# A change to a kernel

A Trainium2 kernel in raw Bass. Each change is traced through the code before it is run; then its result is given, and at the end why.

## The inputs

From the reference program:

~~~python
D_MODEL = 1024
BATCH = 1
SEQ = 256
DEPTH = 2
N_META = 16
N_HEADS = 16
N_KV_HEADS = 4
HEAD_DIM = 64
GROUP = N_HEADS // N_KV_HEADS
WINDOW = 128
BLOCK = 128
ATTN_SCALE = 1.0 / math.sqrt(HEAD_DIM)
Q_DIM = N_HEADS * HEAD_DIM
KV_DIM = N_KV_HEADS * HEAD_DIM
QKV_DIM = Q_DIM + 2 * KV_DIM
NEG_INF = -1e30
NUM_BUCKETS = 32
MAX_EXACT = NUM_BUCKETS // 2
MAX_DISTANCE = 128
RWKV_HEAD = 64
RWKV_HEADS = D_MODEL // RWKV_HEAD
D_DECAY_LORA = 64
D_AAA_LORA = 64
D_GATE_LORA = 160
GN_EPS = 64e-5
D_FF = int(round(8 * D_MODEL / 3 / 256)) * 256
N_EXPERTS = 8
TOP_K = 2
D_FF_EXPERT = 7 * D_MODEL // 2
ALPHA = (2 * DEPTH) ** 0.25
BETA = (8 * DEPTH) ** -0.25
LN_EPS = 1e-5
N_ATTN = (DEPTH + 1) // 2
N_RWKV = DEPTH // 2
kernel_name = "hybrid_swa_sink_rwkv7_moe_deepnorm"
~~~

The reference program's inputs, by name, type and shape:

~~~text
x: float32 [1, 256, 1024]
meta_tokens: float32 [16, 1024]
rel_bias: float32 [32, 16]
ln_mix_g: float32 [2, 1024]
ln_mix_b: float32 [2, 1024]
ln_ffn_g: float32 [2, 1024]
ln_ffn_b: float32 [2, 1024]
attn_w_qkv: float32 [1, 1024, 1536]
attn_b_qkv: float32 [1, 1536]
attn_sinks: float32 [1, 16]
attn_w_o: float32 [1, 1024, 1024]
rwkv_mu: float32 [1, 6, 1024]
rwkv_w0: float32 [1, 1024]
rwkv_w1: float32 [1, 1024, 64]
rwkv_w2: float32 [1, 64, 1024]
rwkv_a0: float32 [1, 1024]
rwkv_a1: float32 [1, 1024, 64]
rwkv_a2: float32 [1, 64, 1024]
rwkv_g1: float32 [1, 1024, 160]
rwkv_g2: float32 [1, 160, 1024]
rwkv_k_k: float32 [1, 1024]
rwkv_k_a: float32 [1, 1024]
rwkv_r_k: float32 [1, 16, 64]
rwkv_w_rkv: float32 [1, 3, 1024, 1024]
rwkv_lnx_g: float32 [1, 1024]
rwkv_lnx_b: float32 [1, 1024]
rwkv_w_o: float32 [1, 1024, 1024]
ffn_w_gu: float32 [1, 1024, 5632]
ffn_w_down: float32 [1, 2816, 1024]
moe_router: float32 [1, 1024, 8]
moe_w_gu: float32 [1, 8, 1024, 7168]
moe_w_down: float32 [1, 8, 3584, 1024]
~~~

## The kernel

This version passes the check below. Parts that the changes do not touch are left out, as marked.

~~~python
from contextlib import ExitStack
import numpy as np
import concourse.bass as bass
from concourse import mybir
from concourse.alu_op_type import AluOpType as ALU
F32, I32 = mybir.dt.float32, mybir.dt.int32
F32R = mybir.dt.float32r
ACT = mybir.ActivationFunctionType
AX = mybir.AxisListType
P = 128
D = 1024
KC = D // P
N_META, SEQ = 16, 256
T = N_META + SEQ
HEADS, KV_HEADS, HD = 16, 4, 64
WINDOW = 128
D_FF, D_FFE, EXPERTS = 2816, 3584, 8
FT, FTE = D_FF // P, D_FFE // P
ALPHA = 4 ** 0.25
LN_EPS, GN_EPS = 1e-5, 64e-5
DECAY = float(np.exp(-0.5))
NEG = -1e30
TILES = 16
SLOTS = 7
SL_QK, SL_V, SL_WO = 0, 5, 6
SL_GU = SL_WO + 4
SL_DN = SL_GU + FT
SL_RKV = SL_DN + FT * KC // TILES
SL_O2 = SL_RKV + 12
# ... lines 30 to 32 left out
Q_TILES = [(0, 96, 96), (96, 96, 192), (192, 80, 272)]
KN_AT = [0, 96, 288]
KN_ALL = 560
Q_MAX = 96
LINE = 2 * T - 1
CH = 64
N_CH = -(-T // CH)
LEVELS = [2, 4, 8, 16, 32]
VECS = ["g0", "b0", "g1", "b1", "g2", "b2", "g3", "b3", "mu_r", "mu_k", "mu_v", "mu_w", "mu_a", "mu_g",
        "w0", "a0", "k_k", "k_a", "r_k", "lnx_g", "lnx_b", "b_q"]
VCOL = {n: KC * i for i, n in enumerate(VECS)}
VCOL["b_k"] = KC * len(VECS)
N_VEC = KC * len(VECS) + 2
def recurrence_order():
    def halves(names, c, i=0):
        return [(x, c, i, g) for x in names for g in range(2)]
    parts = {}
    for c in range(N_CH):
# ... lines 51 to 53 left out
        for i in range(len(levels_of(c))):
            parts["level", c, i] = (halves(["u"], c, i) + [(x, c, i, g) for g in range(2) for x in ("tu", "tut")],
# ... lines 56 to 66 stand in the diff
        while state or ahead:
            if state:
# ... lines 69 to 73 left out
    return order, {x: n + 1 for n, x in enumerate(pe)}, {x: n + 1 for n, x in enumerate(dve)}
def tokens_of(c):
# ... lines 76 to 82 stand in the diff
CAP = 96
TOKENS = T - N_META
# ... lines 85 to 90 left out
LN_READY = 10
ARENA = 28800
SPARE = 2432
# ... lines 94 to 96 left out
MASKS = ["low2", "low2T", "upper_eq", "upper"] + [f"off{b}" for b in LEVELS] + ["eye64"]
def build(nc, A, OUT):
    ctx = ExitStack()
    with ctx:
        def sb(name, shape, dtype=F32):
            return ctx.enter_context(nc.sbuf_tensor(name, shape, dtype))
        def sem(name):
            return ctx.enter_context(nc.semaphore(name))
        ring = sb("ring", [P, SLOTS, TILES * P])
        h = sb("h", [P, KC, T])
        with nc.sbuf_tensor("z", [P, KC, T], F32) as z, nc.sbuf_tensor("sq", [P, KC, T], F32) as sq:
            pass
        z_r, sq_r = sb("z_rounded", [P, KC, T], F32R), sb("sq_rounded", [P, KC, T], F32R)
        rstd = sb("rstd", [P, T])
        eye = sb("eye", [P, P])
        ones_d = sb("ones_d", [P, P])
        same_head = sb("same_head", [P, P])
        mean_head = sb("mean_head", [P, P])
        vec = sb("vec", [P, N_VEC])
        wc = sb("wc", [P, KC, N_CH])
        flag = ctx.enter_context(nc.sbuf_tensor("flag", [P, 1], I32))
        with nc.sbuf_tensor("arena", [P, ARENA], F32) as arena, nc.sbuf_tensor("spare", [P, SPARE], F32) as spare:
            pass
        def rounded(name, start, shape):
            with ExitStack() as place:
                if start:
# ... lines 123 to 129 stand in the diff
            v = memory[:, start:start + n]
            if len(shape) == 1:
                return v
            names = "abcd"[:len(shape)]
            return v.rearrange(f"p ({' '.join(names)}) -> p {' '.join(names)}", **dict(zip(names, shape)))
        masks = carve(0, len(MASKS), CH, memory=spare)
        to_head = carve(len(MASKS) * CH, KC, HEADS, memory=spare)
        from_head = carve(len(MASKS) * CH + KC * HEADS, KC, P, memory=spare)[0:HEADS]
        def columns_of(l):
            return slice(N_META if l == 3 else 0, T)
        def v_of(name, m):
            return vec[:, VCOL[name] + m:VCOL[name] + m + 1]
        def v_all(name, n=T):
            return vec[:, VCOL[name]:VCOL[name] + KC].unsqueeze(2).broadcast_to([P, KC, n])
        qk = carve(0, 10, T)
        vn = carve(2720, 3, 256)
        bias = carve(3488, HEADS * KN_ALL)
        sb_ = carve(12448, 2, 2, T + 1)
        pr = carve(13540, 2, 2, T + 1)
        prT = carve(14632, 2, 2, 3, 96)
        o_hi = rounded("o_hi", 15784, [P, KC, T])
        o_lo = rounded("o_lo", 15784 + KC * T, [P, KC, T])
        line = carve(17960, 2 * LINE)
# ... lines 153 to 173 left out
        r_ = carve(0, KC, T)
        k_ = carve(2176, KC, T)
        v_ = carve(4352, KC, T)
        kk = carve(6528, KC, T)
        a_ = carve(8704, KC, T)
# ... lines 179 to 194 stand in the diff
        b_ra, k_ra, bk_nat = pair[0:2], pair[2:4], pair[4:6]
        mrb, ltm = [x[:, 0] for x in b_ra], [x[:, 1] for x in b_ra]
# ... lines 197 to 225 left out
        before = next_of(EXPERTS, EXPERTS)
# ... lines 227 to 241 left out
        hi_free, slab_used = sem("rounded_weights_used"), sem("slab_multiplied")
# ... lines 243 to 245 left out
        mix_hi_set, mix_split = sem("mix_rounded"), sem("mix_split")
# ... lines 247 to 251 left out
        x_hi_ps, x_lo_ps = sem("gathered_hi_in_psum"), sem("gathered_lo_in_psum")
        x_hi_kept, x_lo_kept = sem("gathered_hi_kept"), sem("gathered_lo_kept")
# ... lines 254 to 260 stand in the diff
        s_line_out = sem("bias_line_stored")
        s_bias = [sem(f"bias{t}_loaded") for t in range(len(Q_TILES))]
        s_ones = sem("ones_row_set")
        qkv_kept = sem("qkv_kept")
# ... lines 265 to 272 left out
        ln_dve = [sem(f"ln{i}_vector_steps") for i in range(4)]
        ln_act = [sem(f"ln{i}_scalar_steps") for i in range(4)]
# ... lines 275 to 281 stand in the diff
        gn_dve, gn_act, gn_pe = sem("gn_vector_steps"), sem("gn_scalar_steps"), sem("gn_sums")
# ... lines 283 to 320 left out
        def _(pool):
            pool.dma_start(bv[0:1, :], A["b_v"]).then_inc(s_bv, 16)
            pool.dma_start(sinks[:, :], A["sinks"].broadcast_to([P, HEADS])).then_inc(s_sinks, 16)
            pool.dma_start(vec[:, :], A["vecs"]).then_inc(s_const, 16)
            pool.dma_start(eye[:, :], A["squares"][:, 0:P]).then_inc(s_const, 16)
            pool.dma_start(ones_d[:, :], A["squares"][:, P:2 * P]).then_inc(s_const, 16)
            pool.dma_start(same_head[:, :], A["squares"][:, 2 * P:3 * P]).then_inc(s_const, 16)
            pool.dma_start(mean_head[:, :], A["squares"][:, 3 * P:4 * P]).then_inc(s_const, 16)
            pool.dma_start(masks[:, :, :], A["masks"]).then_inc(s_const, 16)
            pool.dma_start(to_head[:, :, :], A["to_head"]).then_inc(s_const, 16)
# ... lines 331 to 349 stand in the diff
            pool.dma_start(places, A["places"][:, 0:PASSES * CAP + P]).then_inc(s_router, 16)
            pool.dma_start(ones[:, :], A["places"][:, PASSES * CAP + P:]).then_inc(s_router, 16)
        @block.tensor
        def _(pe):
            def products(n, b, width, pieces, tokens_stay=False, before=None):
# ... lines 355 to 369 left out
            def linear(base, outs, chunks, x_hi, x_lo, ready, kept=None, before_out=0):
                for n in range(base, base + outs * chunks // TILES):
                    tiles = [divmod((n - base) * TILES + t, chunks) for t in range(TILES)]
                    def before(t):
                        m, k = tiles[t]
                        if k == 0 and kept is not None and m + before_out >= 8:
                            pe.wait_ge(kept, m + before_out - 7)
                        if m == 0:
                            pe.wait_ge(ready[0], ready[1] + k)
                    products(n, n % 2, P, [(t, x_hi(k), x_lo(k), PS[:, m, 0:T], k == 0, k == chunks - 1)
                                           for t, (m, k) in enumerate(tiles)], before=before)
# ... lines 381 to 402 left out
                def before(t):
                    m, k = 2 * n + t // 8, t % 8
                    if k == 0 and m >= 8:
                        pe.wait_ge(qkv_kept, m - 7)
                    if m == 0:
                        pe.wait_ge(h_split, k + 1)
# ... lines 409 to 422 left out
            def scores(u):
                t, m = units[u]
                q0, qn, kn = Q_TILES[t]
                if u >= 2:
# ... lines 427 to 433 stand in the diff
                kn = Q_TILES[units[u][0]][2]
                return [(i, min(P, kn - P * i)) for i in range(-(-kn // P))]
            def probs_times_values(u):
                t, m = units[u]
                qn = Q_TILES[t][1]
# ... lines 439 to 467 left out
            with pe.Fori(0, FT // 2) as j:
                for f in range(2):
                    def before(t):
                        if t == 0:
                            pe.wait_ge(gu_free, 2 * j + (f + 1))
                        if f == 0 and t < 8:
                            pe.wait_ge(h_split, KC + t + 1)
                    products(2 * j + (SL_GU + f), (SL_GU + f) % 2, P,
                             [(t, h_hi[:, t % 8, :], h_lo[:, t % 8, :], PS[:, 2 * f + t // 8, 0:T], t % 8 == 0, t % 8 == 7)
                              for t in range(TILES)], before=before)
# ... lines 478 to 508 stand in the diff
                    mm = pe.matmul(PS[:, m, 0:T], square, x(m), start=True, stop=True)
                mm.then_inc(done, 1)
            def head_rows(wait, value, done):
                pe.wait_ge(wait, value)
                for m in range(KC):
                    mm = pe.matmul(PS[0:HEADS, 0, 0:T], to_head[:, m, :], sq[:, m, :], start=m == 0, stop=m == KC - 1)
                mm.then_inc(done, 1)
            def rows_to_features(wait, value, done):
                pe.wait_ge(wait, value)
# ... lines 518 to 527 stand in the diff
                    for i, (lhsT, rhs) in enumerate(pairs):
# ... lines 529 to 531 left out
                mm.then_inc(c_pe, 1)
# ... lines 533 to 552 left out
            state = lambda m, p: st[64 * p:64 * p + 64, m, :]
# ... lines 554 to 560 stand in the diff
                if part == "first":
                    A, B, K, V = (by_feature(x, c) for x in (kk, a_, k_, v_))
# ... lines 563 to 587 left out
                elif part == "x":
                    pairs = [(by_token(mak[q], c, n), by_token(vnat[q], c, CH))]
                    if c:
                        pairs.append((by_feature(kk, c), state))
                    for g in range(2):
# ... lines 593 to 599 stand in the diff
                        dv(g, "xm", c)
                        dv(g, "t+", c, last)
                        per_head(g, 6, n, CH, (by_token(ttm[q], c, n), by_token(xm, c, CH)))
                elif part == "y":
                    pairs = [(by_token(sam, c, CH), by_token(mrb[q], c, n)),
                             (by_token(vnat[q], c, CH), by_token(mrk[q], c, n))]
                    if c:
# ... lines 607 to 614 stand in the diff
            head_sums(mean_head[:, :], lambda m: r_[:, m, :], c_dve, len(DV), gn_pe)
# ... lines 616 to 619 left out
            pe.wait_ge(ln_act[2], LN_READY + 7)
# ... lines 621 to 741 left out
        def _(act):
            def round_slab(n):
                act.wait_ge(loaded[n % SLOTS], 16 * (n // SLOTS + 1))
                if n >= 2:
                    act.wait_ge(hi_free, n - 1)
                    act.wait_ge(slab_taken, n - 1)
                act.activation(w_hi[:, n % 2, :], ring[:, n % SLOTS, :], ACT.Copy).then_inc(hi_set, 1)
# ... lines 749 to 763 left out
            for k in range(KC):
                act.activation(sq_r[:, k, :], h[:, k, :], ACT.Copy).then_inc(h_hi_set, 1)
# ... lines 766 to 768 left out
            for m in range(10):
                if m % 2 == 0:
# ... lines 771 to 777 stand in the diff
                n = min(P, T - P * t)
                act.activation(vn[0:n, t, :], PS[0:n, 2 + t, 0:256], ACT.Copy).then_inc(qkv_kept, 1)
            units = [(t, m) for t in range(3) for m in range(8)]
            def exps(u):
                q0, qn, kn = Q_TILES[units[u][0]]
                act.wait_ge(sc_dve, 4 * (u + 1))
                for p in range(2):
                    a = act.activation(pr[0:qn, u % 2, p, 0:kn + 1], sb_[0:qn, u % 2, p, 0:kn + 1], ACT.Exp,
                                       bias=negm[0:qn, u % 2, p:p + 1], accum_out=den[0:qn, u % 2, p:p + 1])
# ... lines 787 to 793 left out
            for u, (t, m) in enumerate(units):
                q0, qn, kn = Q_TILES[t]
                if u + 1 < len(units):
                    exps(u + 1)
                act.wait_ge(pT_ps, u + 1)
# ... lines 799 to 807 stand in the diff
            keep_out(len(units) - 1)
# ... lines 809 to 814 left out
            for f in range(FT):
# ... lines 816 to 819 left out
                act.activation(sg[:, :], PS[:, 2 * (f % 2), 0:T], ACT.Sigmoid).then_inc(dense_sig, 1)
                if f:
                    round_hidden(f - 1)
            round_hidden(FT - 1)
# ... lines 824 to 861 stand in the diff
            round_slab(SL_O2)
            act.wait_ge(gn_dve, 1)
            act.activation(sq[:, :, :], r_[:, :, 0:T], ACT.Square).then_inc(gn_act, 1)
            act.wait_ge(gn_dve, 2)
            act.activation(rstd[0:HEADS, :], rstd[0:HEADS, :], ACT.Sqrt).then_inc(gn_act, 1)
# ... lines 867 to 940 left out
        def _(dve):
# ... lines 942 to 944 left out
                def step(self, ins):
                    self.n = self.n + 1
                    ins.then_inc(self.s, 1)
                    dve.wait_ge(self.s, self.n)
                def mark(self, ins):
                    self.n = self.n + 1
                    ins.then_inc(self.s, 1)
            tt = lambda o, a, b, op=ALU.mult: dve.tensor_tensor(out=o, in0=a, in1=b, op=op)
            def split_slab(n):
                dve.wait_ge(hi_set, n + 1)
                if n >= 2:
                    dve.wait_ge(slab_used, n - 1)
                tt(w_lo[:, n % 2, :], ring[:, n % SLOTS, :], w_hi[:, n % 2, :].bitcast(F32), ALU.subtract)\
                    .then_inc(slab_taken, 1)
            def left(lo, x, hi, wait, value, done):
                dve.wait_ge(wait, value)
                tt(lo, x, hi.bitcast(F32), ALU.subtract).then_inc(done, 1)
# ... lines 962 to 1040 left out
            for f in range(FT):
# ... lines 1042 to 1045 left out
                tt(gu[:, :], sg[:, :], PS[:, 2 * (f % 2), 0:T]).then_inc(dense_gate, 1)
                dve.wait_ge(dense_gate, f + 1)
                tt(dh[:, f % 2, :], gu[:, :], PS[:, 2 * (f % 2) + 1, 0:T]).then_inc(gu_free, 1)
                if f:
                    split_hidden(f - 1)
# ... lines 1051 to 1126 stand in the diff
                ins.then_inc(c_dve, 1)
                steps.append(ins)
            def begin():
                if len(steps) > 1:
                    dve.wait_ge(c_dve, len(steps) - 1)
# ... lines 1132 to 1134 left out
            for part, c, *level in order:
# ... lines 1136 to 1173 left out
                elif part == "level":
                    both(None, otm, ltm[q], mask(f"off{LEVELS[i]}", n))
                    both("u", um, 0)
                    for g in range(2):
                        dve.wait_ge(c_pe, PT["tut", c, i, g])
# ... lines 1179 to 1191 stand in the diff
            dve.wait_ge(c_dve, len(DV))
            s = Steps(gn_dve)
            y = r_[:, :, :]
            dve.wait_ge(c_pe, len(PT))
# ... lines 1196 to 1346 left out
def slabs_of(tiles):
    n = tiles.shape[0] // TILES
    return tiles.reshape(n, TILES, P, P).transpose(0, 2, 1, 3).reshape(n, P, TILES * P)
def tiles_of(w):
    k, m = w.shape
    return w.reshape(k // P, P, m // P, P).transpose(2, 0, 1, 3).reshape(-1, P, P)
# ... lines 1353 to 1381 left out
    before = np.broadcast_to((np.arange(8)[None, :] < np.arange(8)[:, None]).astype(np.float32), (P, 8, 8))
# ... lines 1383 to 1386 left out
    to_head = np.zeros((P, KC, HEADS), np.float32)
    from_head = np.zeros((HEADS, KC, P), np.float32)
# ... lines 1389 to 1395 left out
def layout(x, meta_tokens, rel_bias, ln_mix_g, ln_mix_b, ln_ffn_g, ln_ffn_b, attn_w_qkv, attn_b_qkv, attn_sinks,
# ... lines 1397 to 1402 left out
    wq, wk, wv = wqkv[:, :D][:, feats], wqkv[:, D:D + 256], wqkv[:, D + 256:]
# ... lines 1404 to 1410 stand in the diff
        parts += [gate_up.reshape(GROUPS * SL_GROUP, P, TILES * P), down]
    vecs = [ln_mix_g[0], ln_mix_b[0], ln_ffn_g[0], ln_ffn_b[0], ln_mix_g[1], ln_mix_b[1], ln_ffn_g[1], ln_ffn_b[1],
# ... lines 1413 to 1421 stand in the diff
        "slabs": np.concatenate(parts, 0),
# ... lines 1423 to 1436 left out
    A = {n[3:]: nc.dram_tensor(n, a.shape, F32, kind="ExternalInput").ap() for n, a in arrays.items()}
# ... lines 1438 to 1441 left out
~~~

## The check

Each version is built for the chip and then run in the instruction-level simulator with its race detector on. The run must end, and the outputs must be finite and agree with the reference within bounds. A version can fail by a data race, a semaphore race, a deadlock, NaN or inf, wrong values, a read of memory that it has not written, or a refusal by the build. The simulator fills memory that was never written with NaN and refuses most reads of bytes that still belong to an earlier tile.

## Change 1, to the kernel above

~~~diff
--- before.py
+++ after.py
@@ -56,11 +56,12 @@
                                     halves(["otm", "um", "t+"], c, i))
         parts["x", c] = halves(["x"], c), halves(["xm"], c)
         parts["sa", c] = halves(["sa"], c), halves(["sam"], c)
-        parts["y", c] = halves(["y"], c), halves(["y"], c)
+        parts["y", c] = halves(["y"], c), halves(["y"], c) + halves(["bonus"], c)
+        parts["rk", c] = [], [("rk", c, 0, 0), ("rkr", c, 0, 0)]
         parts["s", c] = halves(["s"], c), halves(["st0", "st"], c)
     order = [("first", 0)] + [("level", 0, i) for i in range(len(levels_of(0)))]
     for c in range(N_CH):
-        state = [("x", c), ("sa", c), ("y", c)] + ([("s", c)] if c < N_CH - 1 else [])
+        state = [("x", c), ("rk", c), ("sa", c), ("y", c)] + ([("s", c)] if c < N_CH - 1 else [])
         ahead = []
         if c + 1 < N_CH:
             ahead = [("first", c + 1)] + [("level", c + 1, i) for i in range(len(levels_of(c + 1)))]
@@ -76,7 +77,12 @@
     return min(CH, T - CH * c)
 def levels_of(c):
     return [b for b in LEVELS if b < tokens_of(c)]
-PRE_KN, PRE_KK, PRE_SCAN, PRE_LAST = 8, 11, 6, 19
+PRE = {n: i + 1 for i, n in enumerate(["omk", "restart", "starts", "scan0", "scan1", "a_em", "k_em", "k", "sums",
+                                       "root", "kk0", "kk1", "kk2", "a", "kk_e1", "wc", "st"])}
+PRE_A = {n: i + 1 for i, n in enumerate(["e1", "em", "em_omk", "kk", "square", "sqrt"])}
+ITEMS = [("g", 0), ("g", 1)] + [x for m in range(KC) for x in
+                                [("w", m), ("a", m)] + ([("g", m + 2)] if m + 2 < KC else [])]
+R_BANK = [0, 1, 2, 3, 2, 3, 0, 1]
 GROUP = 512
 GROUPS = D_FFE // GROUP
 SL_GROUP = 4
@@ -123,7 +129,7 @@
                     place.enter_context(nc.sbuf_tensor(f"before_{name}", [P, start], F32R))
                 return place.enter_context(nc.sbuf_tensor(name, shape, F32R))
         PS = ctx.enter_context(nc.psum_tensor("PS", [P, 8, 512], F32))
-        scratch = nc.dram_tensor("bias_lines", (HEADS, Q_MAX, 2 * LINE), F32, kind="Internal").ap()
+        scratch = nc.dram_tensor("bias_lines", (HEADS, 2 * LINE), F32, kind="Internal").ap()
         def carve(start, *shape, memory=arena):
             n = int(np.prod(shape))
             assert start + n <= memory.shape[1], (start, shape)
@@ -179,16 +185,21 @@
         cum = carve(10880, KC, T)
         g_ = carve(13056, KC, T)
         OV = 15232
-        mix = carve(OV, 2, KC, T)
-        mix_hi, mix_lo = sq_r, rounded("mix_lo", 6528, [P, KC, T])
-        lora1 = carve(8704, KC, 288)
-        lora2 = carve(OV + 5376, 4, D)
+        mix_w, mix_a, mix_g = carve(0, KC, T), carve(2176, KC, T), carve(4352, KC, T)
+        lora1 = carve(12928, KC, 288)
+        g2 = carve(17408, 2, D)
+        w2a2 = carve(19584, D)
+        hidden = carve(6528, 3, T)
+        mix = [carve(OV, KC, T), carve(0, KC, T), carve(OV, KC, T)]
+        mix_hi = [sq_r, rounded("mix_k_hi", 6528, [P, KC, T]), sq_r]
+        mix_lo = [rounded("mix_lo", OV, [P, KC, T]), rounded("mix_k_lo", 0, [P, KC, T])]
+        mix_lo.append(mix_lo[0])
+        omk = carve(1856, KC, memory=spare)
+        restart = carve(1856 + KC, 2, T, memory=spare)
         out_hi = rounded("out_hi", 2176, [P, KC, T])
         out_lo = rounded("out_lo", 4352, [P, KC, T])
-        t1 = carve(OV, KC, T)
         e1 = carve(OV + T * KC, KC, T)
-        em = carve(OV + 2 * T * KC, KC, T)
-        restart = z
+        em = cum
         slot = [carve(OV + 512 * i, KC, CH) for i in range(7)]
         um, otm, xm, sam, st, *vnat = slot
         pair = [carve(OV + 512 * (7 + 2 * i), 2, KC, CH) for i in range(6)]
@@ -254,7 +265,7 @@
         s_const = sem("consts_loaded")
         s_attn = sem("attn_consts_loaded")
         s_h0, s_bv, s_sinks = sem("h0_loaded"), sem("value_bias_loaded"), sem("sinks_loaded")
-        s_lora = sem("lora_loaded")
+        s_lora1, s_lora2 = sem("lora_in_loaded"), sem("lora_out_loaded")
         s_router = sem("router_loaded")
         s_line_ps = sem("bias_line_in_psum")
         s_line = sem("bias_line_kept")
@@ -275,7 +286,8 @@
         mixed, xx_steps = sem("mixed"), sem("shift_steps")
         rkv_kept = sem("rkv_kept")
         l1_ps, l1_kept = sem("lora_in_psum"), sem("lora_kept")
-        l2_ps, l2_kept = sem("lora_out_in_psum"), sem("lora_out_kept")
+        l2_ps, l2_kept, g_kept = sem("lora_out_in_psum"), sem("lora_wa_kept"), sem("lora_g_kept")
+        r_kept = sem("r_times_decay_kept")
         pads = sem("pads_cleared")
         pre_dve, pre_act, pre_pe = sem("prep_vector_steps"), sem("prep_scalar_steps"), sem("prep_sums")
         c_dve, c_pe = sem("chunk_vector_steps"), sem("chunk_products")
@@ -331,19 +343,18 @@
             pool.dma_start(from_head[:, :, :], A["from_head"]).then_inc(s_const, 16)
             pool.memset(ones_row[0:1, :], 1.0).then_inc(s_ones, 1)
             pool.wait_ge(s_line, 3)
-            pool.dma_start(scratch, line[0:HEADS, :].unsqueeze(1).broadcast_to([HEADS, Q_MAX, 2 * LINE]))\
+            pool.dma_start(scratch, line[0:HEADS, :])\
                 .then_inc(s_line_out, 16)
             pool.wait_ge(s_line_out, 16)
             for t, (q0, qn, kn) in enumerate(Q_TILES):
                 for s, k0, k1 in ((0, 0, N_META), (1, N_META, kn)):
-                    src = bass.AP(tensor=scratch.tensor, offset=s * LINE + T - 1 - q0 + k0,
-                                  ap=[[2 * LINE - 1, qn], [Q_MAX * 2 * LINE, HEADS], [1, k1 - k0]])
+                    src = bass.AP(tensor=scratch.tensor, offset=s * LINE + T - q0 - qn + k0,
+                                  ap=[[1, qn], [2 * LINE, HEADS], [1, k1 - k0]])
                     pool.dma_start(bias_of(t)[0:qn, :, k0:k1], src).then_inc(s_bias[t], 16)
-            pool.wait_ge(ln_act[1], LN_READY + 7)
-            pool.wait_ge(slab_used, SL_RKV)
-            pool.dma_start(lora1[:, :, :], A["lora1"]).then_inc(s_lora, 16)
-            pool.wait_ge(slab_used, SL_O2)
-            pool.dma_start(lora2[:, :, :], A["lora2"]).then_inc(s_lora, 16)
+            pool.wait_ge(slab_used, SL_DN + 2)
+            pool.dma_start(lora1[:, :, :], A["lora1"]).then_inc(s_lora1, 16)
+            pool.dma_start(w2a2, A["lora2"][:, 0, :]).then_inc(s_lora2, 16)
+            pool.dma_start(g2[:, :, :], A["lora2"][:, 1:3, :]).then_inc(s_lora2, 16)
             pool.wait_ge(slab_used, SL_MOE)
             pool.dma_start(router[:, :, :], A["router"]).then_inc(s_router, 16)
             pool.dma_start(before[:, :, :], A["before"]).then_inc(s_router, 16)
@@ -427,7 +438,7 @@
                     pe.wait_ge(sc_dve, 4 * (u - 1))
                 for p in range(2):
                     o = slice(64 * p, 64 * p + 64)
-                    mm = pe.matmul(PS[0:qn, 2 * (u % 2) + p, 0:kn], qk[o, m, q0:q0 + qn],
+                    mm = pe.matmul(PS[0:qn, 2 * (u % 2) + p, 0:kn], qk[o, m, T - q0 - qn:T - q0],
                                    qk[o, 8 + m // 4, 0:kn], start=True, stop=True)
                 mm.then_inc(sc_ps, 1)
             def parts(u):
@@ -478,31 +489,82 @@
             pe.wait_ge(gu_free, FT + 2)
             linear(SL_DN, 8, FT, lambda k: dh_hi[:, k, :], lambda k: dh_lo[:, k, :], (dense_split, 1))
             layer_norm(1)
+            pe.wait_ge(s_lora1, 16)
+            for k in range(KC):
+                pe.wait_ge(mixed, k + 1)
+                for c0, n, b in ((128, 128, 2), (256, 32, 3)):
+                    mm = pe.matmul(PS[0:n, b, 0:T], lora1[:, k, c0:c0 + n], mix_g[:, k, :],
+                                   start=k == 0, stop=k == KC - 1)
+            mm.then_inc(l1_ps, 1)
+            for k in range(KC):
+                pe.wait_ge(mixed, 8 + 2 * (k + 1))
+                for p, x in ((0, mix_w), (1, mix_a)):
+                    mm = pe.matmul(PS[64 * p:64 * p + 64, 4, 0:T], lora1[:, k, 64 * p:64 * p + 64], x[:, k, :],
+                                   start=k == 0, stop=k == KC - 1)
+            mm.then_inc(l1_ps, 1)
+            def bank_free(i):
+                if i >= 8:
+                    x = ITEMS[i - 8][0] == "g"
+                    pe.wait_ge(g_kept if x else l2_kept,
+                               len([0 for y in ITEMS[:i - 7] if (y[0] == "g") == x]))
+            pe.wait_ge(s_lora2, 32)
+            pe.wait_ge(l1_kept, 1)
+            for i, (name, m) in enumerate(ITEMS):
+                at = slice(P * m, P * (m + 1))
+                if name == "g":
+                    bank_free(i)
+                    pe.matmul(PS[:, i % 8, 0:T], g2[:, 0, at], hidden[:, 1, :], start=True, stop=False)
+                    pe.matmul(PS[:, i % 8, 0:T], g2[0:32, 1, at], hidden[0:32, 2, :], start=False, stop=True)\
+                        .then_inc(l2_ps, 1)
+                elif name == "w":
+                    pe.wait_ge(l1_kept, 2)
+                    bank_free(i)
+                    bank_free(i + 1)
+                    for p in range(2):
+                        pe.matmul(PS[:, (i + p) % 8, 0:T], w2a2[64 * p:64 * p + 64, at],
+                                  hidden[64 * p:64 * p + 64, 0, :], start=True, stop=True).then_inc(l2_ps, 1)
+            def head_rows_of_k():
+                pe.wait_ge(pre_act, PRE_A["square"])
+                pe.wait_ge(rkv_kept, 16)
+                for m in range(KC):
+                    mm = pe.matmul(PS[0:HEADS, 7, 0:T], to_head[:, m, :], z[:, m, :], start=m == 0, stop=m == KC - 1)
+                mm.then_inc(pre_pe, 1)
+            def norms_of_k():
+                pe.wait_ge(pre_dve, PRE["root"])
+                pe.wait_ge(r_kept, 2)
+                for m in range(6):
+                    pe.matmul(PS[:, (4 + m) % 8, 0:T], from_head[:, m, :], rstd[0:HEADS, :], start=True, stop=True)
+                for m in range(6, KC):
+                    for i in range(2):
+                        mm = pe.matmul(PS[:, 4 + 2 * (m - 6) + i, T:T + T // 2], from_head[:, m, :],
+                                       rstd[0:HEADS, T // 2 * i:T // 2 * (i + 1)], start=True, stop=True)
+                mm.then_inc(pre_pe, 1)
             for i in range(3):
-                linear(SL_RKV + 4 * i, 8, KC, lambda k: mix_hi[:, k, :], lambda k: mix_lo[:, k, :],
-                       (mix_split, 8 * i + 1), rkv_kept, before_out=8 * i)
-            pe.wait_ge(s_lora, 32)
-            pe.wait_ge(rkv_kept, 24)
-            for i, c0, n, b in ((3, 0, 64, 0), (4, 64, 64, 1), (5, 128, 128, 2), (5, 256, 32, 3)):
-                pe.wait_ge(mixed, 8 * (i + 1))
-                for k in range(KC):
-                    mm = pe.matmul(PS[0:n, b, 0:T], lora1[:, k, c0:c0 + n], mix[:, i % 2, k, :],
-                                   start=k == 0, stop=k == KC - 1)
-                mm.then_inc(l1_ps, 1)
-            pe.wait_ge(l1_kept, 4)
-            for i in range(24):
-                j, m = i // 8, i % 8
-                if i >= 8:
-                    pe.wait_ge(l2_kept, i - 7)
-                if j < 2:
-                    mm = pe.matmul(PS[:, i % 8, 0:T], lora2[0:64, j, m * P:(m + 1) * P], sq[0:64, j, :],
-                                   start=True, stop=True)
-                else:
-                    pe.matmul(PS[:, i % 8, 0:T], lora2[:, 2, m * P:(m + 1) * P], sq[:, 2, :],
-                              start=True, stop=False)
-                    mm = pe.matmul(PS[:, i % 8, 0:T], lora2[0:32, 3, m * P:(m + 1) * P], sq[0:32, 3, :],
-                                   start=False, stop=True)
-                mm.then_inc(l2_ps, 1)
+                for n in range(SL_RKV + 4 * i, SL_RKV + 4 * (i + 1)):
+                    base = SL_RKV + 4 * i
+                    def before(t):
+                        m, k = divmod((n - base) * TILES + t, KC)
+                        if k == 0:
+                            if i == 0:
+                                bank_free(len(ITEMS) + m)
+                            elif i == 1:
+                                pe.wait_ge(rkv_kept, m + 1)
+                            elif m < 4:
+                                pe.wait_ge(rkv_kept, 8 + m + 1)
+                            elif m < 6:
+                                pe.wait_ge(r_kept, m - 1)
+                            else:
+                                pe.wait_ge(pre_dve, PRE["kk1"])
+                        if m == 0:
+                            pe.wait_ge(mix_split, 8 * i + k + 1)
+                    products(n, n % 2, P, [(t, mix_hi[i][:, k, :], mix_lo[i][:, k, :],
+                                            PS[:, R_BANK[m] if i == 2 else m, 0:T], k == 0, k == KC - 1)
+                                           for t in range(TILES) for m, k in [divmod((n - base) * TILES + t, KC)]],
+                             before=before)
+                    if i == 2 and n == base:
+                        head_rows_of_k()
+                    if i == 2 and n == base + 1:
+                        norms_of_k()
             def head_sums(square, x, wait, value, done):
                 pe.wait_ge(wait, value)
                 for m in range(KC):
@@ -518,10 +580,6 @@
                 for m in range(KC):
                     mm = pe.matmul(PS[:, m, 0:T], from_head[:, m, :], rstd[0:HEADS, :], start=True, stop=True)
                 mm.then_inc(done, 1)
-            pe.wait_ge(l2_kept, 24)
-            head_rows(pre_act, 1, pre_pe)
-            rows_to_features(pre_dve, PRE_KN, pre_pe)
-            head_sums(same_head[:, :], lambda m: t1[:, m, :], pre_dve, PRE_KK, pre_pe)
             def per_head(g, b, n_out, width, *pairs, col=0):
                 for m in range(4 * g, 4 * g + 4):
                     at = col + CH * (m - 4 * g)
@@ -554,7 +612,8 @@
             order, _, DV = recurrence_order()
             def dv(g, name, c, i=0):
                 pe.wait_ge(c_dve, DV[name, c, i, g])
-            pe.wait_ge(pre_dve, PRE_LAST)
+            pe.wait_ge(r_kept, 8)
+            pe.wait_ge(pre_dve, PRE["st"])
             for part, c, *level in order:
                 n, q = tokens_of(c), c % 2
                 last = len(levels_of(c)) - 1
@@ -593,7 +652,7 @@
                         dv(g, "vnat", c)
                         if c:
                             dv(g, "st", c - 1)
-                            dv(g, "y", c - 1)
+                            dv(g, "bonus", c - 1)
                         per_head(g, 4, n, CH, *pairs)
                 elif part == "sa":
                     for g in range(2):
@@ -607,8 +666,12 @@
                         pairs.append((state, by_feature(r_, c)))
                     for g in range(2):
                         dv(g, "sam", c)
+                        dv(0, "rkr", c)
+                        for m in range(4 * g, 4 * g + 4):
+                            pe.matmul(PS[:, 4 + g, 256 + CH * (m % 4):256 + CH * (m % 4) + n], same_head[:, :],
+                                      z[:, m, CH * c:CH * c + n], start=True, stop=True)
                         per_head(g, 4, 64, n, *pairs)
-                else:
+                elif part == "s":
                     for g in range(2):
                         per_head(g, 6, 64, CH, (by_token(bnat[q], c, CH), by_token(sam, c, CH)),
                                  (by_token(knat[q], c, CH), by_token(vnat[q], c, CH)))
@@ -771,7 +834,8 @@
                     round_slab(m // 2 + 2)
                 act.wait_ge(slab_used, m // 2 + 1)
                 b = v_of("b_q", m) if m < 8 else v_of("b_k", m - 8)
-                act.activation(qk[:, m, :], PS[:, m % 8, 0:T], ACT.Identity, bias=b).then_inc(qkv_kept, 1)
+                act.activation(qk[:, m, ::-1] if m < 8 else qk[:, m, :], PS[:, m % 8, 0:T], ACT.Identity, bias=b)\
+                    .then_inc(qkv_kept, 1)
             round_slab(SL_V + 2)
             act.wait_ge(slab_used, SL_V + 1)
             for t in range(3):
@@ -799,9 +863,9 @@
                 full, part = kn // P, kn % P
                 src = PS[:, 4:6, 0:288].rearrange("p b (i q) -> p b i q", i=3)
                 if full:
-                    a = act.activation(prT[:, u % 2, :, 0:full, 0:qn], src[:, :, 0:full, 0:qn], ACT.Copy)
+                    a = act.activation(prT[:, u % 2, :, 0:full, 0:qn], src[:, :, 0:full, qn - 1::-1], ACT.Copy)
                 if part:
-                    a = act.activation(prT[0:part, u % 2, :, full, 0:qn], src[0:part, :, full, 0:qn], ACT.Copy)
+                    a = act.activation(prT[0:part, u % 2, :, full, 0:qn], src[0:part, :, full, qn - 1::-1], ACT.Copy)
                 a.then_inc(pT_kept, 1)
                 if u >= 1:
                     keep_out(u - 1)
@@ -824,38 +888,56 @@
             for n in range(SL_DN, SL_RKV):
                 round_slab(n + 2)
             layer_norm(1)
-            def round_mix(i):
-                if i:
-                    act.wait_ge(slab_used, SL_RKV + 4 * i)
-                for k in range(KC):
-                    act.wait_ge(mixed, 8 * i + k + 1)
-                    act.activation(mix_hi[:, k, :], mix[:, i % 2, k, :], ACT.Copy).then_inc(mix_hi_set, 1)
-            for i in range(3):
-                round_mix(i)
-                for n in range(SL_RKV + 4 * i, SL_RKV + 4 * (i + 1)):
-                    if n + 2 < SL_O2:
-                        round_slab(n + 2)
+            def round_mix(i, ks):
+                for k in ks:
+                    act.wait_ge(mixed, 24 + 8 * i + k + 1)
+                    act.activation(mix_hi[i][:, k, :], mix[i][:, k, :], ACT.Copy).then_inc(mix_hi_set, 1)
+            act.wait_ge(l1_ps, 1)
+            act.activation(hidden[:, 1, :], PS[:, 2, 0:T], ACT.Sigmoid)
+            act.activation(hidden[0:32, 2, :], PS[0:32, 3, 0:T], ACT.Sigmoid).then_inc(l1_kept, 1)
+            act.wait_ge(l1_ps, 2)
+            act.activation(hidden[0:64, 0, :], PS[0:64, 4, 0:T], ACT.Tanh)
+            act.activation(hidden[64:128, 0, :], PS[64:128, 4, 0:T], ACT.Copy).then_inc(l1_kept, 1)
+            for i, (name, m) in enumerate(ITEMS):
+                if name == "g":
+                    continue
+                act.wait_ge(l2_ps, i + 1)
+                out, bias = (cum, "w0") if name == "w" else (a_, "a0")
+                act.activation(out[:, m, :], PS[:, i % 8, 0:T], ACT.Sigmoid, bias=v_of(bias, m)).then_inc(l2_kept, 1)
+                if name == "a":
+                    round_mix(0, [m])
+            for j in range(12):
+                n = SL_RKV + j
+                if n + 2 < SL_O2:
+                    round_slab(n + 2)
+                if j == 7:
+                    act.wait_ge(pre_dve, PRE["a_em"])
+                    for k in range(KC):
+                        a = act.activation(em[:, k, :], em[:, k, :], ACT.Copy, scale=omk[:, k:k + 1])
+                    a.then_inc(pre_act, 1)
+                if j < 8:
                     act.wait_ge(slab_used, n + 1)
-                    for m in (2 * (n - SL_RKV) % 8, 2 * (n - SL_RKV) % 8 + 1):
-                        act.activation((r_, k_, v_)[i][:, m, 0:T], PS[:, m, 0:T], ACT.Copy).then_inc(rkv_kept, 1)
-            for i, (n, f) in enumerate(((64, ACT.Tanh), (64, ACT.Copy), (128, ACT.Sigmoid), (32, ACT.Sigmoid))):
-                act.wait_ge(l1_ps, i + 1)
-                act.activation(sq[0:n, i, :], PS[0:n, i, 0:T], f).then_inc(l1_kept, 1)
-            for i in range(24):
-                j, m = i // 8, i % 8
-                act.wait_ge(l2_ps, i + 1)
-                if j < 2:
-                    a = act.activation((cum, a_)[j][:, m, 0:T], PS[:, m, 0:T], ACT.Sigmoid,
-                                       bias=v_of(("w0", "a0")[j], m))
-                else:
-                    a = act.activation(g_[:, m, :], PS[:, m, 0:T], ACT.Copy)
-                a.then_inc(l2_kept, 1)
-            act.wait_ge(pre_dve, 1)
-            act.activation(sq[:, :, :], kk[:, :, :], ACT.Square).then_inc(pre_act, 1)
-            act.wait_ge(pre_dve, PRE_SCAN)
-            act.activation(e1[:, :, :], cum[:, :, :], ACT.Exp, scale=-DECAY).then_inc(pre_act, 1)
-            act.activation(em[:, :, :], cum[:, :, :], ACT.Exp, scale=DECAY).then_inc(pre_act, 1)
-            act.wait_ge(pre_dve, PRE_KN - 1)
+                    for m in (2 * j % 8, 2 * j % 8 + 1):
+                        act.activation((v_, k_)[j // 4][:, m, :], PS[:, m, 0:T], ACT.Copy).then_inc(rkv_kept, 1)
+                if j in (0, 1):
+                    round_mix(1, range(4 * j, 4 * j + 4))
+                if j == 4:
+                    act.wait_ge(pre_dve, PRE["scan1"])
+                    act.activation(e1[:, :, :], cum[:, :, :], ACT.Exp, scale=-DECAY).then_inc(pre_act, 1)
+                if j in (5, 6):
+                    round_mix(2, range(4 * (j - 5), 4 * (j - 5) + 4))
+                if j == 5:
+                    act.wait_ge(pre_act, PRE_A["e1"])
+                    act.activation(em[:, :, :], cum[:, :, :], ACT.Exp, scale=DECAY).then_inc(pre_act, 1)
+                if j == 7:
+                    act.wait_ge(rkv_kept, 16)
+                    for k in range(KC):
+                        a = act.activation(kk[:, k, :], k_[:, k, :], ACT.Copy, scale=v_of("k_k", k))
+                    a.then_inc(pre_act, 1)
+                    act.wait_ge(mixed, 48)
+                    act.wait_ge(pre_act, PRE_A["kk"])
+                    act.activation(z[:, :, :], kk[:, :, :], ACT.Square).then_inc(pre_act, 1)
+            act.wait_ge(pre_dve, PRE["sums"])
             act.activation(rstd[0:HEADS, :], rstd[0:HEADS, :], ACT.Sqrt).then_inc(pre_act, 1)
             act.wait_ge(c_dve, len(recurrence_order()[2]))
             act.wait_ge(c_pe, len(recurrence_order()[1]))
@@ -1051,76 +1133,114 @@
             split_hidden(FT - 1)
             residual(1, SL_DN, FT)
             layer_norm(1)
-            dve.wait_ge(ln_act[1], LN_READY + 7)
             s = Steps(xx_steps)
-            s.mark(dve.tensor_tensor(out=z[:, :, 1:T], in0=h[:, :, 0:T - 1], in1=h[:, :, 1:T], op=ALU.subtract))
-            s.step(dve.tensor_scalar(z[:, :, 0:1], h[:, :, 0:1], -1.0, None, ALU.mult))
-            def mixture(i, k):
-                name = ("mu_r", "mu_k", "mu_v", "mu_w", "mu_a", "mu_g")[i]
-                dve.scalar_tensor_tensor(out=mix[:, i % 2, k, :], in0=z[:, k, :], scalar=v_of(name, k),
+            def shift(k):
+                dve.wait_ge(ln_act[1], LN_READY + k)
+                tt(z[:, k, 1:T], h[:, k, 0:T - 1], h[:, k, 1:T], ALU.subtract)
+                s.mark(dve.tensor_scalar(z[:, k, 0:1], h[:, k, 0:1], -1.0, None, ALU.mult))
+            def mixture(out, name, k):
+                dve.scalar_tensor_tensor(out=out[:, k, :], in0=z[:, k, :], scalar=v_of(name, k),
                                          in1=h[:, k, :], op0=ALU.mult, op1=ALU.add).then_inc(mixed, 1)
             def split_mix(i, k):
-                dve.wait_ge(mixed, 8 * i + k + 1)
-                left(mix_lo[:, k, :], mix[:, i % 2, k, :], mix_hi[:, k, :], mix_hi_set, 8 * i + k + 1, mix_split)
-            mixture(0, 0)
+                dve.wait_ge(mixed, 24 + 8 * i + k + 1)
+                left(mix_lo[i][:, k, :], mix[i][:, k, :], mix_hi[i][:, k, :], mix_hi_set, 8 * i + k + 1, mix_split)
+            def keep_gate(m):
+                i = ITEMS.index(("g", m))
+                dve.wait_ge(l2_ps, i + 1)
+                dve.tensor_copy(g_[:, m, :], PS[:, i % 8, 0:T]).then_inc(g_kept, 1)
+            shift(0)
             for k in range(KC):
                 if k + 1 < KC:
-                    mixture(0, k + 1)
+                    shift(k + 1)
+                dve.wait_ge(xx_steps, k + 1)
+                mixture(mix_g, "mu_g", k)
+            for k in range(KC):
+                mixture(mix_w, "mu_w", k)
+                mixture(mix_a, "mu_a", k)
+            for k in range(KC):
+                mixture(mix[0], "mu_v", k)
+                if k in (4, 6):
+                    keep_gate((k - 4) // 2)
+            for k in range(KC):
+                if k + 2 < KC:
+                    keep_gate(k + 2)
                 split_mix(0, k)
-            for i in range(3):
-                for n in range(SL_RKV + 4 * i, SL_RKV + 4 * (i + 1)):
-                    if n + 2 < SL_O2:
-                        split_slab(n + 2)
-                    if n == SL_RKV + 4 * i:
-                        for k in range(KC):
-                            mixture(i + 1, k)
-                if i < 2:
-                    for k in range(KC):
-                        split_mix(i + 1, k)
-            for k in range(KC):
-                mixture(4, k)
-            dve.wait_ge(l1_ps, 1)
-            for k in range(KC):
-                mixture(5, k)
             s = Steps(pre_dve)
             flat = lambda x: x.rearrange("p a b -> p (a b)")
-            dve.wait_ge(rkv_kept, 24)
-            s.step(tt(kk[:, :, :], k_[:, :, :], v_all("k_k")))
-            s.step(dve.memset(restart[:, :, :], 1.0))
+            def pre(name, ins):
+                s.step(ins)
+                assert s.n == PRE[name], name
+            def keep_r(m):
+                dve.wait_ge(pre_act, PRE_A["e1"])
+                tt(r_[:, m, :], PS[:, R_BANK[m], 0:T], e1[:, m, :]).then_inc(r_kept, 1)
+            pre("omk", dve.tensor_scalar(omk, vec[:, VCOL["k_a"]:VCOL["k_a"] + KC], -1.0, 1.0, ALU.mult, ALU.add))
+            pre("restart", dve.memset(restart[:, :, :], 1.0))
             for c in range(N_CH):
                 i = dve.memset(restart[:, :, CH * c:CH * c + 1], 0.0)
-            s.step(i)
-            dve.wait_ge(l2_kept, 16)
-            s.step(dve.scalar_tensor_tensor(out=t1[:, :, :], in0=a_[:, :, :], scalar=-1.0, in1=v_all("k_a"),
-                                            op0=ALU.add, op1=ALU.mult))
-            s.step(dve.scalar_tensor_tensor(out=k_[:, :, :], in0=t1[:, :, :], scalar=1.0, in1=k_[:, :, :],
-                                            op0=ALU.add, op1=ALU.mult))
-            s.step(dve.tensor_tensor_scan(flat(cum), flat(restart), flat(cum), 0.0, ALU.mult, ALU.add))
-            assert s.n == PRE_SCAN
-            dve.wait_ge(pre_pe, 1)
-            s.mark(dve.tensor_scalar(rstd[0:HEADS, :], PS[0:HEADS, 0, 0:T], 1e-24, None, ALU.max))
-            dve.wait_ge(pre_act, 4)
-            s.step(dve.reciprocal(rstd[0:HEADS, :], rstd[0:HEADS, :]))
-            assert s.n == PRE_KN
-            s.step(tt(t1[:, :, :], r_[:, :, :], k_[:, :, :]))
-            s.step(tt(t1[:, :, :], t1[:, :, :], v_all("r_k")))
-            dve.wait_ge(pre_pe, 2)
-            s.step(tt(kk[:, :, :], kk[:, :, :], PS[:, :, 0:T]))
-            assert s.n == PRE_KK
-            s.step(dve.scalar_tensor_tensor(out=a_[:, :, :], in0=a_[:, :, :], scalar=-1.0, in1=kk[:, :, :],
-                                            op0=ALU.mult, op1=ALU.mult))
-            s.step(tt(r_[:, :, :], r_[:, :, :], e1[:, :, :]))
-            s.step(tt(a_[:, :, :], a_[:, :, :], em[:, :, :]))
-            s.step(tt(k_[:, :, :], k_[:, :, :], em[:, :, :]))
-            for c in range(N_CH):
-                i = tt(kk[:, :, CH * c + 1:CH * c + tokens_of(c)], kk[:, :, CH * c + 1:CH * c + tokens_of(c)],
-                       e1[:, :, CH * c:CH * c + tokens_of(c) - 1])
-            s.step(i)
-            s.step(dve.tensor_copy(wc[:, :, 0:N_CH - 1], e1[:, :, CH - 1:CH * (N_CH - 1):CH]))
-            dve.wait_ge(pre_pe, 3)
-            s.step(tt(z[:, :, :], PS[:, :, 0:T], v_[:, :, :]))
-            s.step(dve.memset(st[:, :, :], 0.0))
-            assert s.n == PRE_LAST
+            pre("starts", i)
+            for j in range(12):
+                n = SL_RKV + j
+                if n + 2 < SL_O2:
+                    split_slab(n + 2)
+                if j in (0, 1):
+                    for k in range(4 * j, 4 * j + 4):
+                        mixture(mix[1], "mu_k", k)
+                if j in (1, 2):
+                    for k in range(4 * (j - 1), 4 * j):
+                        split_mix(1, k)
+                if j in (2, 3):
+                    dve.wait_ge(l2_kept, 16)
+                    for k in range(4 * (j - 2), 4 * (j - 1), 2):
+                        i = dve.tensor_tensor_scan(flat(cum[:, k:k + 2, :]), flat(restart), flat(cum[:, k:k + 2, :]),
+                                                   0.0, ALU.mult, ALU.add)
+                    pre(f"scan{j - 2}", i)
+                if j in (4, 5):
+                    for k in range(4 * (j - 4), 4 * (j - 4) + 4):
+                        mixture(mix[2], "mu_r", k)
+                if j in (5, 6):
+                    for k in range(4 * (j - 5), 4 * (j - 4)):
+                        split_mix(2, k)
+                if j == 6:
+                    dve.wait_ge(pre_act, PRE_A["em"])
+                    pre("a_em", tt(a_[:, :, :], a_[:, :, :], em[:, :, :]))
+                if j == 7:
+                    dve.wait_ge(pre_act, PRE_A["em_omk"])
+                    for k in range(KC):
+                        i = dve.scalar_tensor_tensor(out=em[:, k, :], in0=a_[:, k, :], scalar=v_of("k_a", k),
+                                                     in1=em[:, k, :], op0=ALU.mult, op1=ALU.add)
+                    pre("k_em", i)
+                if j == 8:
+                    dve.wait_ge(slab_used, n + 1)
+                    keep_r(0)
+                    keep_r(1)
+                    dve.wait_ge(pre_act, PRE_A["kk"])
+                    pre("k", tt(k_[:, :, :], k_[:, :, :], em[:, :, :]))
+                    dve.wait_ge(pre_pe, 1)
+                    s.mark(dve.tensor_scalar(rstd[0:HEADS, :], PS[0:HEADS, 7, 0:T], 1e-24, None, ALU.max))
+                    dve.wait_ge(pre_act, PRE_A["sqrt"])
+                    pre("root", dve.reciprocal(rstd[0:HEADS, :], rstd[0:HEADS, :]))
+                if j == 9:
+                    dve.wait_ge(slab_used, n + 1)
+                    keep_r(2)
+                    keep_r(3)
+                    dve.wait_ge(pre_pe, 2)
+                    s.mark(tt(kk[:, 0:4, :], kk[:, 0:4, :], PS[:, 4:8, 0:T]))
+                    s.mark(tt(kk[:, 4:6, :], kk[:, 4:6, :], PS[:, 0:2, 0:T]))
+                    parts = kk[:, 6:8, :].rearrange("p m (i t) -> p (m i) t", i=2)
+                    pre("kk2", tt(parts, parts, PS[:, 4:8, T:T + T // 2]))
+                    pre("a", dve.scalar_tensor_tensor(out=a_[:, :, :], in0=a_[:, :, :], scalar=-1.0, in1=kk[:, :, :],
+                                                      op0=ALU.mult, op1=ALU.mult))
+                    for c in range(N_CH):
+                        t = CH * c + tokens_of(c)
+                        i = tt(kk[:, :, CH * c + 1:t], kk[:, :, CH * c + 1:t], e1[:, :, CH * c:t - 1])
+                    pre("kk_e1", i)
+                    pre("wc", dve.tensor_copy(wc[:, :, 0:N_CH - 1], e1[:, :, CH - 1:CH * (N_CH - 1):CH]))
+                if j > 9:
+                    dve.wait_ge(slab_used, n + 1)
+                    keep_r(2 * j - 16)
+                    keep_r(2 * j - 15)
+            dve.wait_ge(r_kept, 8)
+            pre("st", dve.memset(st[:, :, :], 0.0))
             order, PT, DV = recurrence_order()
             steps = []
             def step(ins):
@@ -1179,13 +1299,23 @@
                         begin()
                         t = t_both[q][:, :, 4 * g:4 * g + 4, 0:n]
                         step(tt(t, t, PS[:, 2 + g, :].rearrange("p (k m t) -> p k m t", k=2, m=4)[:, :, :, 0:n], ALU.add))
+                elif part == "rk":
+                    rk = z[:, :, CH * c:CH * c + n]
+                    begin()
+                    step(tt(rk, r_[:, :, CH * c:CH * c + n], k_[:, :, CH * c:CH * c + n]))
+                    dve.wait_ge(c_dve, len(steps))
+                    step(tt(rk, rk, v_all("r_k", n)))
                 elif part == "x":
                     both("x", xm, 4, width=CH)
                 elif part == "sa":
                     both("sa", sam, 6, width=CH)
                 elif part == "y":
                     both("y", r_[:, :, CH * c:CH * c + n], 4)
-                else:
+                    for g in range(2):
+                        at = (slice(None), slice(4 * g, 4 * g + 4), slice(CH * c, CH * c + n))
+                        begin()
+                        step(tt(z[at], PS[:, 4 + g, 256:512].rearrange("p (m t) -> p m t", m=4)[:, :, 0:n], v_[at]))
+                elif part == "s":
                     both("s", st, st, 6, ALU.add, width=CH)
                     both(None, st, st, wc[:, :, c:c + 1].broadcast_to([P, KC, CH]), width=CH)
             assert len(steps) == len(DV)
@@ -1404,7 +1534,7 @@
     v_slab = wv.reshape(KC, P, 256).transpose(1, 0, 2).reshape(1, P, KC * 256)
     parts = [slabs_of(tiles_of(np.concatenate([wq, wk], 1))), v_slab, slabs_of(tiles_of(attn_w_o[0][feats])),
              slabs_of(gate_up_tiles(ffn_w_gu[0])), slabs_of(tiles_of(ffn_w_down[0]))]
-    parts += [slabs_of(tiles_of(rwkv_w_rkv[0, i])) for i in range(3)] + [slabs_of(tiles_of(rwkv_w_o[0]))]
+    parts += [slabs_of(tiles_of(rwkv_w_rkv[0, i])) for i in (2, 1, 0)] + [slabs_of(tiles_of(rwkv_w_o[0]))]
     for e in range(EXPERTS):
         down = moe_w_down[0, e].reshape(FTE // 2, 2, P, D).transpose(0, 2, 1, 3).reshape(FTE // 2, P, 2 * D)
         gate_up = moe_w_gu[0, e].reshape(2, KC // 2, P, 2, GROUPS, GROUP).transpose(4, 3, 0, 2, 1, 5)
@@ -1413,9 +1543,9 @@
             *rwkv_mu[0][[0, 2, 3, 1, 4, 5]], rwkv_w0[0], rwkv_a0[0], rwkv_k_k[0], rwkv_k_a[0],
             rwkv_r_k[0].reshape(-1), rwkv_lnx_g[0], rwkv_lnx_b[0], bqkv[:D][feats], bqkv[D:D + 256]]
     lora1 = np.concatenate([rwkv_w1[0], rwkv_a1[0], rwkv_g1[0]], 1).reshape(KC, P, 288).transpose(1, 0, 2)
-    lora2 = np.zeros((P, 4, D), np.float32)
-    lora2[0:64, 0], lora2[0:64, 1] = rwkv_w2[0], rwkv_a2[0]
-    lora2[:, 2], lora2[0:32, 3] = rwkv_g2[0][0:P], rwkv_g2[0][P:]
+    lora2 = np.zeros((P, 3, D), np.float32)
+    lora2[0:64, 0], lora2[64:, 0] = rwkv_w2[0], rwkv_a2[0]
+    lora2[:, 1], lora2[0:32, 2] = rwkv_g2[0][0:P], rwkv_g2[0][P:]
     h0 = np.concatenate([meta_tokens, x[0]], 0)
     return {
         "h0": h0.T.reshape(KC, P, T).transpose(1, 0, 2),
~~~

### Trace

1. Hunks in order.
- Recurrence list: adds "rk" (DVE only, entries rk, rkr) and "bonus" halves after y.
- Constants: PRE, PRE_A, ITEMS (24 entries), R_BANK.
- scratch loses its Q_MAX dimension; arena layout (mix_w/a/g, lora1, g2, w2a2, hidden, mix lists, em = cum); omk and restart in spare.
- Semaphores: s_lora1/s_lora2, g_kept, r_kept.
- Pool: one stored line per head, new bias AP, earlier LoRA loads.
- scores and qk use reversed queries; prT reads back reversed.
- PE: LoRA first, then V, K, R products, head norms folded in; bonus matmul in "y".
- ACT and DVE rewritten to match; slab order (2,1,0); lora2 packed into 3 columns.

2. Bias and reversed queries. Old row i read `T - 1 - q0 + k0` plus i·(2·LINE−1), so within its copy the offset is T−1−q0−i+k0. New row j reads T−q0−qn+k0+j; j = qn−1−i gives the same number. qk is written `::-1`, so `T - q0 - qn:T - q0` holds tokens q0+qn−1 down to q0: the same reversed order. prT reads `qn - 1::-1`, restoring order before V. The DRAM read follows `pool.wait_ge(s_line_out, 16)`. An activation with step −1 is an ordinary element step. The unseen softmax lines work per row. Consistent.

3. Arena, with KC·T = 2176: r_ 0, k_ 2176, v_ 4352, kk 6528, a_ 8704, cum 10880, g_ 13056, OV 15232. lora1 spans 12928–15232 (cum's last 128 words and g_); g2 17408–19456 under e1 17408–19584; hidden 6528–7344 under mix_k_hi and kk; mix_w under mix[1] and r_. Spare: 640+128+1024 = 1792, and 1856+8+544 = 2408 ≤ 2432. Other users of spare are left out.
Does cum or g_ overwrite lora1 early? ACT writes cum after `act.wait_ge(l1_ps, 2)` and l2_ps; keep_gate waits l2_ps, behind the lora1 matmuls, and the Trainium skill states that MATMULs complete in program order. Safe.
Does mix_k_hi overwrite hidden? ACT has waited l2_ps 24 for a7, so every hidden reader is done.
Does e1 overwrite g2? Same wait. lora1's load waits `SL_DN + 2`: 32 tiles cover all 22 k of m=0, so every hidden split is over. The dense buffers' places are left out.

4. LoRA products. mixed: 8 for g, 24 after w and a; PE waits k+1, then 8+2(k+1). Round and split wait 24+8i+k+1; the end is 48. Banks 2 and 3 each hold one group. Bank 4 holds two interleaved groups on partitions 0–63 and 64–127; the Trainium skill's PSUM page calls groups in different quadrants independent. Good. s_lora2 collects 16+16 and is waited at 32.
ITEMS: g0 g1 w0 a0 g2 w1 a1 g3 w2 a2 … g7 at 19, w6 a6 w7 a7 at 20–23. Item i increments l2_ps to i+1. Item 2 in bank 2 waits `l1_kept, 2`. Item 8 asks g_kept 1, item 9 g_kept 2; item 10 (g4) asks l2_kept 1; item 11 (w3) checks items 3 and 4, thus l2_kept 2 and g_kept 3. V product m checks item 16+m, in bank m; m=3 asks g_kept 8. ACT keeps w/a and DVE keeps g in that order, so counts name the right entry.
Could DVE wait in a ring? keep_gate(2) precedes split_mix(0,0); the latter needs a0 kept and rounded, which needs only items 2 and 3. Item 11 needs g2, already kept. No ring.

5. Buffers through the 12 slabs. mix_lo[0] is written in place over mix[0], elementwise and after ACT rounded it. mixture(mix[2]) at j=4 follows split_slab(SL_RKV+6), which waits slab_used SL_RKV+5, past every V slab. ACT's rewrite of sq_r waits on those mixed values. v_ (over mix_g) and k_ (over mix_a) are written after l1_ps 2. kk is written at j=7 after slab_used SL_RKV+8, so mix_k_hi is dead. keep_r(0) runs after slab 8, so mix_lo[1] is dead too.

6. Preparation counters. DVE: omk 1, restart 2, starts 3, scan0 4, scan1 5, a_em 6, k_em 7, k 8, sums 9, root 10, kk0 11, kk1 12, kk2 13, a 14, kk_e1 15, wc 16, st 17. ACT: e1 at j=4, em j=5, em_omk, kk, square at j=7, sqrt after the loop: 1 to 6. Both match the lists. pre_pe reaches 2.
Deadlock: DVE j=6 needs em (ACT j=5); ACT j=7 needs a_em (DVE j=6) after its round_slab; DVE j=7 needs em_omk. At j=8 DVE waits for sqrt, while ACT must first round slab 11, whose hi_free needs PE through slab 9. PE slab 9 needs its split (DVE j=7) and head_rows_of_k, which needs square; none needs sqrt. norms_of_k comes after slab 9. It closes.
Arithmetic: em becomes em·(1−k_a)+a·em·k_a, so k_ equals k·(1+(a−1)k_a)·em; a_ becomes −a·em·kk; r_ is r·e1. These equal the old values.

7. PSUM for K and R. K's bank m waits rkv_kept m+1. R m=0..3 waits rkv_kept 9..12; m=4,5 in banks 2,3 wait r_kept 3,4; m=6,7 in banks 0,1 wait kk1, after DVE has read norms 4 and 5 there. head_rows_of_k uses bank 7 after rkv_kept 16. Norms 0–3 use banks 4–7, 4–5 banks 0–1 after r_kept 2, and 6–7 columns 272–408 of banks 4–7. A second start there clears bits, not data, and each product is complete alone. The kk view merges stride 136, giving m6 halves in banks 4,5 and m7 in 6,7, as written.
DVE reads bank 7 before root; PE waits root. No collision found.

8. ACT.Copy with `scale=omk[:, k:k+1]` and `scale=v_of("k_k", k)`: the Trainium skill gives a per-partition scale as an ACTIVATE operand, though it does not say how the builder treats it under Copy. omk was finished at pre_dve 1, before a_em.
The scan over cum[:, k:k+2, :] has 544 elements, the size of restart, whose zeros also restart each row. It waits l2_kept 16.

9. Recurrence. z is head_rows' square until PE reads it; rk's first write follows pre_pe. rk = r_·k_ before "y" overwrites r_; e1 and em cancel. PE waits `dv(0, "rkr", c)` and sam, which follows xm's read of bank 4+g. Bonus takes columns 256–511, y 0–255; the later starts leave the bonus data in place. DVE waits y, behind the bonus matmuls in PE order, then writes z·v. The next x waits bonus of c−1. The last chunk, n=16, reads only the 16 written columns per m. An empty PE list for "rk" has matching absent code, since `else` became `elif part == "s"`. Entries y0 y1 bonus0 bonus1 match emission. The merging loop is left out.
st overlaps e1 and mix_lo; its memset follows slab 11 and r_kept 8, and PE waits PRE["st"].

10. LN tail: shift(k) waits LN_READY+k where k=7 equals the old full wait; z rows are per k. The layer-norm body is left out. Slabs (2,1,0) agree with mu_v, mu_k, mu_r and v_, k_, r_. lora2 rows 64–127 match w2a2 and hidden.

11. Forecast: no fault stands in the printed lines. The riskiest new access is R's reuse of banks 0 and 1 after the norms, closed by `pe.wait_ge(pre_dve, PRE["kk1"])`. What remains is the unseen pads, spare users and dense layout. A pass is expected.

Verdict before the run: it passes the check (chance of passing: 80 in 100).

### Result

The version passed the check. It also gave the right result on a Trainium2 chip.

## Why change 1 passed

A near version failed with a data race:

~~~text
PsumBankConflict: PSUM bank conflict (core 0): DVE READ(PS) and the earlier PE WRITE(PS) both use PSUM bank 4, partitions 0-31, and nothing orders them: the earlier instruction is PE instruction #5149 and engine DVE is only synchronized with PE instructions through #5140.
Prior Instruction I-5040 :  PE Matmult out=[dt.float32@PS_set+2048:[[4096, 64], [1, 16]]] in=[dt.float32@arena_set+256:[[28800, 64], [1, 16]], dt.float32@arena_set+17280:[[28800, 64], [1, 64]]] start_tensor_calc=False stop_tensor_calc=True tile_size=(64, 64) tile_position=(0, 0) 
[cut]
~~~

From that version to this one:

~~~diff
--- before.py
+++ after.py
@@ -57,11 +57,10 @@
         parts["x", c] = halves(["x"], c), halves(["xm"], c)
         parts["sa", c] = halves(["sa"], c), halves(["sam"], c)
-        parts["y", c] = halves(["y"], c), halves(["y"], c)
+        parts["y", c] = halves(["y"], c), halves(["y"], c) + halves(["bonus"], c)
         parts["rk", c] = [], [("rk", c, 0, 0), ("rkr", c, 0, 0)]
-        parts["bonus", c] = halves(["bonus"], c), halves(["bonus"], c)
         parts["s", c] = halves(["s"], c), halves(["st0", "st"], c)
     order = [("first", 0)] + [("level", 0, i) for i in range(len(levels_of(0)))]
     for c in range(N_CH):
-        state = [("x", c), ("rk", c), ("sa", c), ("bonus", c), ("y", c)] + ([("s", c)] if c < N_CH - 1 else [])
+        state = [("x", c), ("rk", c), ("sa", c), ("y", c)] + ([("s", c)] if c < N_CH - 1 else [])
         ahead = []
         if c + 1 < N_CH:
@@ -654,15 +653,6 @@
                         if c:
                             dv(g, "st", c - 1)
-                            dv(g, "y", c - 1)
+                            dv(g, "bonus", c - 1)
                         per_head(g, 4, n, CH, *pairs)
-                elif part == "bonus":
-                    dv(0, "rkr", c)
-                    for g in range(2):
-                        if c:
-                            dv(g, "bonus", c - 1)
-                        for m in range(4 * g, 4 * g + 4):
-                            mm = pe.matmul(PS[:, 4 + g, 256 + CH * (m % 4):256 + CH * (m % 4) + n], same_head[:, :],
-                                           z[:, m, CH * c:CH * c + n], start=True, stop=True)
-                        mm.then_inc(c_pe, 1)
                 elif part == "sa":
                     for g in range(2):
@@ -677,4 +667,8 @@
                     for g in range(2):
                         dv(g, "sam", c)
+                        dv(0, "rkr", c)
+                        for m in range(4 * g, 4 * g + 4):
+                            pe.matmul(PS[:, 4 + g, 256 + CH * (m % 4):256 + CH * (m % 4) + n], same_head[:, :],
+                                      z[:, m, CH * c:CH * c + n], start=True, stop=True)
                         per_head(g, 4, 64, n, *pairs)
                 elif part == "s":
@@ -1312,10 +1306,4 @@
                     dve.wait_ge(c_dve, len(steps))
                     step(tt(rk, rk, v_all("r_k", n)))
-                elif part == "bonus":
-                    for g in range(2):
-                        at = (slice(None), slice(4 * g, 4 * g + 4), slice(CH * c, CH * c + n))
-                        dve.wait_ge(c_pe, PT["bonus", c, 0, g])
-                        begin()
-                        step(tt(z[at], PS[:, 4 + g, 256:512].rearrange("p (m t) -> p m t", m=4)[:, :, 0:n], v_[at]))
                 elif part == "x":
                     both("x", xm, 4, width=CH)
@@ -1324,4 +1312,8 @@
                 elif part == "y":
                     both("y", r_[:, :, CH * c:CH * c + n], 4)
+                    for g in range(2):
+                        at = (slice(None), slice(4 * g, 4 * g + 4), slice(CH * c, CH * c + n))
+                        begin()
+                        step(tt(z[at], PS[:, 4 + g, 256:512].rearrange("p (m t) -> p m t", m=4)[:, :, 0:n], v_[at]))
                 elif part == "s":
                     both("s", st, st, 6, ALU.add, width=CH)
~~~

The easiest place to break is PSUM bank 4+g in "y", where PE writes y products into columns 0–255 and the bonus product into 256–511, and DVE reads both.

The bonus matmuls now stand before `per_head(g, 4, 64, n, *pairs)`. The DVE read of `PS[:, 4 + g, 256:512]` follows `both("y", ...)`, whose body is left out but which must take its y count from the increment behind both sets of products. The next writer of the bank waits `dv(g, "bonus", c - 1)` in "x".

The near version gave the bonus its own part ahead of "y". DVE waited only `PT["bonus", c, 0, g]`, while PE's y products waited only `dv(g, "sam", c)`, a step DVE takes before its bonus read. The message shows this: DVE was synchronized through #5140, PE wrote #5149. The matmul printed as I-5040 writes offset 2048 (bank 4), 16 columns, from arena 256 (`r_`, last chunk) and 17280 (`st`): the state product of "y". The DVE read is likely the bonus of g=0.

The message names the conflict by bank and quadrant, and the Trainium skill gives the rule: order accesses by bank and quadrant; disjoint columns do not help.

The trace in hindsight. The forecast was right. Step 9 decides it: it names the wait on y behind the bonus matmuls, which is the order that the near version lacked, and the next x waiting for the bonus, which this version needs because DVE now reads the bonus after y. Step 11 ranks another access as riskiest, R's reuse of banks 0 and 1; that one does close with `PRE["kk1"]`, but the near run failed in bank 4. 

The pass settles the doubt in step 8 about Copy with a per-partition scale: it builds and gives right values. It also settles, for this version, the left-out dense layout and users of spare in step 3, the merging loop in step 9 and the layer-norm body in step 10. Those steps rested on unseen lines.

To carry over. When a second product is put into the spare columns of a PSUM bank, check that the reader's wait covers every write PE may issue into that bank and that the bank's next writer waits for the last read, whatever the columns.
